# A change to a kernel

A Trainium2 kernel in raw Bass. Each change is traced through the code before it is run; then its result is given, and at the end why.

## The inputs

From the reference program:

~~~python
D_MODEL = 1024
BATCH = 1
SEQ = 128
DEPTH = 2
DEC_BATCH = 1
DEC_SEQ = 256
PAST_LEN = 128
GRID_W = 64
N_EVEN = (DEPTH + 1) // 2
N_ODD = DEPTH // 2
CONV_DIM = 512
CONV_K = 3
POOL_WINDOWS = (2, 4, 8, 16)
N_POOL = 4
POOL_DIM = 512
POOL_GROUP = POOL_DIM // N_POOL
EVEN_IN = 3 * CONV_DIM + POOL_DIM
EVEN_MIX = CONV_DIM + POOL_DIM
N_HEADS = 8
QK_NOPE = 128
QK_ROPE = 64
QK_HEAD = QK_NOPE + QK_ROPE
V_DIM = 128
Q_RANK = 384
KV_RANK = 256
ROPE_THETA = 10000.0
Q_BLOCK = 128
FNET_GROUPS = 4
FNET_GROUP_DIM = 64
FNET_DIM = FNET_GROUPS * FNET_GROUP_DIM
ODD_IN = Q_RANK + KV_RANK + QK_ROPE + FNET_DIM
ODD_MIX = N_HEADS * V_DIM + FNET_DIM
D_FF = 2816
N_EXPERTS = 8
TOP_K = 2
D_FF_EXPERT = 1792
ALPHA = (2 * DEPTH) ** 0.25
BETA = (8 * DEPTH) ** -0.25
LN_EPS = 1e-5
RMS_EPS = 1e-6
kernel_name = "hybrid_diffusion_prefix_trunk_step"
~~~

The reference program's inputs, by name, type and shape:

~~~text
x_prompt: float32 [1, 128, 1024]
x_sample: float32 [1, 256, 1024]
cache_ckv: float32 [1, 1, 128, 256]
cache_kpe: float32 [1, 1, 128, 64]
c: float32 [1, 1024]
c_ctx: float32 [1024]
ada_w: float32 [2, 1024, 6144]
ada_b: float32 [2, 6144]
ln_g: float32 [2, 2, 1024]
ln_b: float32 [2, 2, 1024]
ev_w_in: float32 [1, 1024, 2048]
ev_conv_w: float32 [1, 3, 512]
ev_pool_w: float32 [1, 4, 128, 128]
ev_pool_scale: float32 [1, 512]
ev_w_out: float32 [1, 1024, 1024]
ffn_w_gate: float32 [1, 1024, 2816]
ffn_w_up: float32 [1, 1024, 2816]
ffn_w_down: float32 [1, 2816, 1024]
od_w_in: float32 [1, 1024, 960]
od_q_norm: float32 [1, 384]
od_kv_norm: float32 [1, 256]
od_w_q_b: float32 [1, 384, 1536]
od_w_kv_b: float32 [1, 256, 2048]
od_fnet_w: float32 [1, 256, 256]
od_w_out: float32 [1, 1280, 1024]
moe_router: float32 [1, 1024, 8]
moe_w_gate: float32 [1, 8, 1024, 1792]
moe_w_up: float32 [1, 8, 1024, 1792]
moe_w_down: float32 [1, 8, 1792, 1024]
~~~

## The kernel

This version passes the check below. Parts that the changes do not touch are left out, as marked.

~~~python
from collections import namedtuple
from contextlib import ExitStack
import numpy as np
import concourse.bass as bass
from concourse import mybir
F32 = mybir.dt.float32
F32R = mybir.dt.float32r
I32 = mybir.dt.int32
ALU = mybir.AluOpType
ACT = mybir.ActivationFunctionType
AX = mybir.AxisListType
P = 128
D = 1024
KD = D // P
SEQ, DEC, PAST = 128, 256, 128
TOK = SEQ + DEC
NG = TOK // P
# ... lines 18 to 36 left out
SLOT = 6144
PANEL = SLOT // KD
NPANEL = 6 * D // PANEL
UCOL = 256
UNITS_FF = FF // UCOL
# ... lines 42 to 52 stand in the diff
        self.blocks = {1: EB, 2: 4, 4: 2}[streams]
        self.first = {1: (0,), 2: (0, EB - 4), 4: (0, 2, 4, EB - 2)}[streams]
        self.width = self.blocks * P
        self.gate, self.up, self.turned, self.tokens, self.down = gate, up, turned, tokens, down
    def home(self, b):
        st = max(i for i, f in enumerate(self.first) if f <= b)
        return (b - self.first[st]) * P + st * self.n
# ... lines 60 to 67 left out
PASSES = (
# ... lines 69 to 75 left out
)
NS = len(PASSES)
# ... lines 78 to 85 stand in the diff
PASS_OF = of_rank(lambda p: p)
ROWS_OF = of_rank(lambda p: P if p == NS else sum(b.n for b in PASSES[p][1:] if b))
def columns(parts):
    at, out = 0, {}
# ... lines 90 to 140 left out
        at = 0
# ... lines 142 to 150 left out
        self.n, self.landed = 0, [0] * RING
    def take(self, dmas):
        n, at = self.n, self.n % RING
# ... lines 154 to 158 left out
        self.landed = [a + b for a, b in zip(self.landed, landed)]
class Ring:
    def __init__(self):
        self.landed, self.used, self.units = [0] * 4, [0] * 4, {}
    def unit(self, name, slot, dmas):
        before = self.used[slot]
# ... lines 165 to 169 left out
        self.eng, self.sem, self.n = eng, sem, 0
# ... lines 171 to 178 left out
    for name, at in ((("evin", 0), 3), (("ada", 3), 0), (("evin", 1), 1), (("ada", 4), 2), (("evin", 2), 3),
                     (("ada", 5), 0), (("evin", 3), 1), (("ada", 6), 2), (("ada", 7), 3)):
# ... lines 181 to 183 left out
    for n, at in ((8, 3), (9, 2)):
        r.unit(("ada", n), at, 1)
    before_ff = list(r.used)
    for name, at in ((("ada", 11), 3), (("odin", 0), 1), (("odin", 1), 2), (("ada", 12), 0), (("ada", 13), 0)):
# ... lines 188 to 190 left out
    for name, at in ((("odout", 0), 2), (("ada", 14), 0), (("odout", 1), 1), (("ada", 15), 3)):
# ... lines 192 to 200 left out
def build(nc, x_prompt, x_sample, cache_ckv, cache_kpe, c, c_ctx, ada_w, ada_b, ln_g, ln_b, ev_w_in, ev_conv_w,
# ... lines 202 to 205 left out
    with ctx:
        def sb(name, shape, dt=F32):
            return ctx.enter_context(nc.sbuf_tensor("sb_" + name, shape, dt))
        def sem(name):
            return ctx.enter_context(nc.semaphore(name))
# ... lines 211 to 213 left out
        WR = sb("ring", [P, 4, SLOT])
        ring_at = nc.sbuf_base - 4 * 4 * SLOT
# ... lines 216 to 220 left out
        ht_at = nc.sbuf_base - 4 * KD * TOK
# ... lines 222 to 230 left out
        COLS = sb("cols", [P, NROWS])
# ... lines 232 to 240 left out
        SCR = sb("scratch", [P, SCRATCH])
        scratch_at = nc.sbuf_base - 4 * SCRATCH
        PS = ctx.enter_context(nc.psum_tensor("ps", [P, 8, 512], F32))
# ... lines 244 to 246 left out
        ident = cst("ident")
# ... lines 248 to 254 left out
        ZW, UW = SEQ + DEC + 4, SEQ + DEC + 32
        UX, UB, Z, UP, ICNT, SA, SBB, CV, MIX, PW = carve(
            4 * TOK, 4 * TOK, 4 * ZW, 4 * UW, 4 * TOK, UW, UW, ZW, 8 * TOK, 4 * P)
        r4 = lambda a, n: a.rearrange("p (a n) -> p a n", a=n)
        UX, UB, Z, UP, ICNT, MIX, PW = (r4(a, n) for a, n in
# ... lines 260 to 265 left out
        HX = AS[:, :].rearrange("p (s k n) -> p s k n", s=2, k=KD)
        HOME = SCR[:, 2560:2560 + SLOT]
        (U, KDUP, CK, _, _, KPT, OC, FNW, GT, AT) = carve(
            NG * ODD_IN, 4 * P, KVR, 3 * TOK, 2 * 512, 512, ODD_ROWS.shape[1], 2 * FD, 2 * TOK, 4992)
# ... lines 270 to 275 left out
        QN, QP, RT, KT, VV, PB, PTB = (AT[:, int(a):int(b)] for a, b in zip(cut[:-1], cut[1:]))
        QN, KT, VV, PB, PTB = (r4(a, n) for a, n in ((QN, 2), (KT, 2), (VV, 4), (PB, 2), (PTB, 2)))
        pair_at = [ring_at + 4 * SLOT * PAIR_SLOT[b] for b in range(2)]
        PWS = [nc.alloc_sbuf_tensor_at(f"sb_pair_w{b}", [P, 2, PAIR_W], F32R, offset=pair_at[b]) for b in range(2)]
        QHI = nc.alloc_sbuf_tensor_at("sb_query_hi", [P, 3, TOK], F32R, offset=pair_at[0] + 8 * PAIR_W)
        CHI = nc.alloc_sbuf_tensor_at("sb_latent_hi", [P, 2, 512], F32R, offset=pair_at[1] + 8 * PAIR_W)
        qlo_at = NG * ODD_IN + 4 * P + KVR
        QLO = nc.alloc_sbuf_tensor_at("sb_query_lo", [P, 3, TOK], F32R, offset=scratch_at + 4 * qlo_at)
        CLO = nc.alloc_sbuf_tensor_at("sb_latent_lo", [P, 2, 512], F32R, offset=scratch_at + 4 * (qlo_at + 3 * TOK))
        odc = lambda name: OC[:, ODD[name][0]:ODD[name][0] + ODD[name][1]]
# ... lines 286 to 299 stand in the diff
        XEW = nc.alloc_sbuf_tensor_at("sb_whole_x", [P, D], F32, offset=ht_at + 16 * EW)
        EHW = [nc.alloc_sbuf_tensor_at(f"sb_whole_h{u}", [P, EW], F32, offset=turned_at[u][0]) for u in range(2)]
        second_h = {2: (lg_at + 2048, lg_at + 4096), 4: (lg_at + 2048, lg_at + 3072)}
        EHS2 = {st: [nc.alloc_sbuf_tensor_at(f"sb_second_h{st}{u}", [P, 1024 // st], F32, offset=second_h[st][u]) for u in range(2)]
                for st in (2, 4)}
        XES2 = nc.alloc_sbuf_tensor_at("sb_second_x", [P, 512], F32, offset=stg_at)
        XT2 = nc.alloc_sbuf_tensor_at("sb_second_rows", [P, D], F32, offset=lg_at + 4096)
        EH2 = nc.alloc_sbuf_tensor_at("sb_second_hidden", [P, 512], F32, offset=scratch_at + 4 * (9 * EW + D))
        PIDX = nc.alloc_sbuf_tensor_at("sb_static_rows", [P, 2, 16], I32, offset=scratch_at + 4 * 12960)
        YO2 = nc.alloc_sbuf_tensor_at("sb_second_out", [P, 512], F32, offset=scratch_at + 4 * 12992)
        assert 12992 + 512 <= SCRATCH
        HK = SCR[:, 8 * EW + D:8 * EW + D + NG * D].rearrange("p (g n) -> p g n", g=NG)
        PM = T[:, 0:TOK].rearrange("p (g n) -> p g n", g=NG)
        PM2 = T[:, TOK:2 * TOK].rearrange("p (g n) -> p g n", g=NG)
        YG = WR[:, 0, 0:NG * D].rearrange("p (g n) -> p g n", g=NG)
        OH = XT[:, 0:TOK]
        YV = SCR[:, 8 * EW + D:8 * EW + 3 * D].rearrange("p (v n) -> p v n", v=2)
        TW = MS[:, 700:700 + 3 * NE * NG].rearrange("p (e g c) -> p e g c", e=NE, g=NG)
        ROWW = MS[:, 780:786].rearrange("p (a c) -> p a c", a=3)
        ROWF, ROWG = MS[:, 500:516], MS[:, 516:532]
        landed = [sem(f"landed{s}") for s in range(4)]
        used = [sem(f"used{s}") for s in range(4)]
        names = """sc_pad cst_in rows_in x_in half_in home_in stored lnp_in pw_in icnt_in oddc_in cache_in kvn_in
            fnw_in rout_in out_done kv_out rows_t cols_ready sc_ready mm_a mm_b st_a st_b cols_t cols_done mt_ready
            xt_t ht_a ht_d u_ps u_act u_dve z_pad mix_conv pp_ready pm_ps mix_pool y_ps y_half var_ready sd_ready ln_x
            g_ps up_ps sil ff_h odi_ps odu ssq odn kd_ready odt_ps odt_a rot_ps kpt_ready latent_lo pair_hi pair_lo f1_ps fa f2_ps ft
            f3_ps gt pj_ps pj_a pj_d qrot_ps qp_ready s_ps nmax e_done p_ready pt_ps pt_ready o_ps o_ready
# ... lines 327 to 333 stand in the diff
         xt_t, ht_a, ht_d, u_ps, u_act, u_dve, z_pad, mix_conv, pp_ready, pm_ps, mix_pool, y_ps, y_half, var_ready, sd_ready,
         ln_x, g_ps, up_ps, sil, ff_h, odi_ps, odu, ssq, odn, kd_ready, odt_ps, odt_a, rot_ps, kpt_ready, latent_lo, pair_hi, pair_lo,
         f1_ps, fa, f2_ps, ft, f3_ps, gt, pj_ps, pj_a, pj_d, qrot_ps, qp_ready, s_ps, nmax, e_done, p_ready, pt_ps,
# ... lines 337 to 346 stand in the diff
        FF_FIRST = [pieces.take(2) for _ in range(4)] + [pieces.take(1)]
        ff_n, ff_landed = pieces.n, list(pieces.landed)
# ... lines 349 to 358 stand in the diff
                r = (first + c) % ESLOTS
                total[r] += 32 if kind == "g" else 16
# ... lines 361 to 366 stand in the diff
                return a * p + b
            j, k = p
            return j * a + (a * (NS + k) + b)
        def owner(p, c):
# ... lines 371 to 413 stand in the diff
            return sum(q < p for q in SECOND) if isinstance(p, int) else len(SECOND)
# ... lines 415 to 421 stand in the diff
            if second or p in WHOLE:
                eng.wait_ge(xe_hi, seen(p, 1 + second))
            else:
                eng.wait_ge(xe_done, split_seen(p, 1) + 1)
        def hidden_split(eng, p, u, second):
            if second or p in WHOLE:
                eng.wait_ge(eht_hi, units_seen(p, u, 1 + second))
            else:
                eng.wait_ge(eht_lo, split_seen(p, 2) + (u + 1))
# ... lines 431 to 433 left out
        def spread(p):
            return SPREAD[blocks_of(p)[0].streams]
        def turn_at(p, before):
            return KD + EB if before in WHOLE else KD + spread(before) + 4
        def streams(bank, b, cols, width):
# ... lines 439 to 460 left out
        def wait_unit(eng, name):
            sl, land, _ = ring.units[name]
# ... lines 463 to 476 left out
        def _(sp):
            def free(name):
                sl, _, before = ring.units[name]
# ... lines 480 to 488 left out
            def raw_free(n, more=0):
                if isinstance(n, int) and n < RING:
                    return
                sp.wait_ge(lo_done, n - (RING - 1) + more)
            def gate_up_piece(piece, gate, up, more=0):
                n, at, _ = piece
                raw_free(n, more)
                dst = RAW[:, at, :].rearrange("p (k n) -> p k n", k=2)
                sp.dma_start(dst[:, :, 0:UCOL], gate).then_inc(raw_in[at], 16)
                sp.dma_start(dst[:, :, UCOL:2 * UCOL], up).then_inc(raw_in[at], 16)
            def down_piece(piece, down, free=False):
                n, at, _ = piece
                if not free:
                    raw_free(n)
                sp.dma_start(RAW[:, at, :], down).then_inc(raw_in[at], 16)
# ... lines 504 to 506 left out
            def ff_gate_up(piece, u, c):
                cols = bass.ds(u * UCOL, UCOL)
                gate_up_piece(piece, fg[:, 2 * c:2 * c + 2, cols], fu[:, 2 * c:2 * c + 2, cols], more=int(c == 0))
# ... lines 510 to 521 stand in the diff
                one, rows, cols = bass.ds(e, 1), slice(k * P, (k + 1) * P), slice(u * EW, (u + 1) * EW)
                sp.dma_start(ERAW[:, r, 0:EW], moe_w_gate[0, one, rows, cols].rearrange("e p n -> p (e n)"))\
                    .then_inc(expert_in[r], 16)
                sp.dma_start(ERAW[:, r, EW:2 * EW], moe_w_up[0, one, rows, cols].rearrange("e p n -> p (e n)"))\
                    .then_inc(expert_in[r], 16)
            def expert_down(piece, e, f):
                r = piece.r
                expert_free(piece)
                sp.dma_start(ERAW[:, r, 0:D], moe_w_down[0, bass.ds(e, 1), f * P:(f + 1) * P, :].rearrange("e p n -> p (e n)"))\
                    .then_inc(expert_in[r], 16)
# ... lines 532 to 580 left out
            def pair(i):
                free(("pair", i))
                at, two = PAIR_SLOT[i % 2], slice(2 * i, 2 * i + 2)
                for k in range(3):
                    sp.dma_start(WR[:, at, 256 * k:256 * (k + 1)].rearrange("p (h c) -> p h c", h=2),
                                 qb[:, k, two, 0:NOPE]).then_inc(landed[at], 16)
                    sp.dma_start(WR[:, at, 768 + P * k:768 + P * (k + 1)].rearrange("p (h c) -> p h c", h=2),
                                 qb[:, k, two, NOPE:NOPE + ROPE]).then_inc(landed[at], 16)
                for k in range(2):
                    sp.dma_start(WR[:, at, 1152 + 256 * k:1408 + 256 * k].rearrange("p (h c) -> p h c", h=2),
                                 kvb[:, k, two, 0:NOPE]).then_inc(landed[at], 16)
                    sp.dma_start(WR[:, at, 1664 + 256 * k:1920 + 256 * k].rearrange("p (h c) -> p h c", h=2),
                                 kvb[:, k, two, NOPE:NOPE + VD]).then_inc(landed[at], 16)
# ... lines 594 to 601 left out
            ada(15)
            sp.wait_ge(used[0], ring.used[0])
# ... lines 604 to 611 stand in the diff
            for c in range(ESLOTS, 2 * KD):
                expert_gate_up(e_piece(0, c), 0, c // KD, c % KD)
# ... lines 614 to 630 left out
            more = more_items(sp)
# ... lines 632 to 650 left out
        def _(pool):
# ... lines 652 to 680 left out
            for g, win in enumerate(WINDOWS):
                pool.wait_ge(u_act, g + 1)
                src, width, step, bufs = UP[:, g, :], UW, 1, (SA, SBB)
# ... lines 684 to 776 left out
            more = more_items(pool)
# ... lines 778 to 784 left out
        def _(act):
# ... lines 786 to 832 left out
            for half in range(2):
                act.wait_ge(xt_t, 2 * NG)
                act.wait_ge(cols_done, MIXER_PANELS if half else HALF_PANELS)
                for b in range(4):
                    k = half * 4 + b
                    turned = PS[:, 3 * half + 1:3 * half + NG, b * P:(b + 1) * P]
# ... lines 839 to 855 left out
            def high(piece, used_up):
                n, at, land = piece
# ... lines 858 to 944 left out
            for i in range(NH // 2):
# ... lines 946 to 950 left out
                for cc in range(NC6 + 2):
# ... lines 952 to 959 left out
                    if cc >= 2:
# ... lines 961 to 963 left out
                        nc.scalar.copy(PTB[:, b % 2, 0:n], PS[:, 2 + b % 2, 0:n]).then_inc(pt_ready, 1)
# ... lines 965 to 969 left out
            for q in range(2 * NG):
                g, half = divmod(q, 2)
                act.wait_ge(hkt_ps, q + 1)
                nc.scalar.copy(HK[:, g, half * 512:(half + 1) * 512], PS[:, 1 + q, :]).then_inc(hk, 1)
            act.wait_ge(d_ready, 1)
            nc.scalar.activation(MS[:, 3:6], MS[:, 0:3], ACT.Exp).then_inc(ex_ready, 1)
            def expert_high(piece, kind):
                n, r = piece.n, piece.r
# ... lines 978 to 987 stand in the diff
                b, more_rows = blocks_of(p)
                act.wait_ge(disp_ps, seen(p, 1))
# ... lines 990 to 993 left out
                nc.scalar.copy(dst, two(6 if p == 0 else b.tokens[0])[:, 0:w]).then_inc(xe_hi, 1)
                if more_rows:
                    i, b = SECOND.index(p), more_rows
                    bank, col = b.tokens
                    act.wait_ge(disp_ps, seen(p, 2))
# ... lines 999 to 1030 stand in the diff
                    act.wait_ge(pick_sb, seen(p, 1))
                    scale = ROWG[:, p:p + 1]
                else:
                    act.wait_ge(pick_sb, nth(p, 1, len(SECOND) + 3))
                    scale = ROWW[:, 2, 1:2]
                nc.scalar.activation(YO[:, 0:w], two(b.down[0])[:, 0:w], ACT.Identity, scale=scale).then_inc(ysb, 1)
# ... lines 1037 to 1043 stand in the diff
            def expert_highs(p, lo, hi):
                for c in range(lo, hi):
                    expert_high(e_piece(p, c), FIRST_KINDS[c] if p == 0 else ITEM_KINDS[c])
            def pass_highs(p, before):
                turn = turn_at(p, before)
# ... lines 1049 to 1056 left out
                turn = min(ITEM_N, 2 * KD + EB + spread(p) + 4)
# ... lines 1058 to 1078 left out
            more = more_items(act)
# ... lines 1080 to 1087 left out
        def _(dve):
# ... lines 1089 to 1273 left out
            def low(piece):
                n, at, _ = piece
# ... lines 1276 to 1461 left out
            def expert_low(piece, kind):
                r = piece.r
                if piece.whole:
# ... lines 1465 to 1471 stand in the diff
                    expert_low(e_piece(p, c), FIRST_KINDS[c] if p == 0 else ITEM_KINDS[c])
            def row_of(ps, need, row, weight):
# ... lines 1474 to 1478 left out
            def picked(p):
                b, more_rows = blocks_of(p)
                ps, ps2 = pick_banks(p)
                if isinstance(p, int) and p < NS - 1:
                    row_of(ps, seen(p, 1), ROWF[:, p:p + 1], ROWG[:, p:p + 1])
                    target(b, ROWF[:, p:p + 1], PIDX[:, 1, p:p + 1])
                    V.tensor_copy(PIDX[:, 0, p:p + 1], ROWF[:, p:p + 1]).then_inc(pick_sb, 1)
                else:
                    dve.wait_ge(pick_ps, seen(p, 1))
# ... lines 1488 to 1583 left out
            def x_low(p):
                if p in WHOLE:
                    return
                b = blocks_of(p)[0]
                w = KD * b.n
# ... lines 1589 to 1608 stand in the diff
                b = blocks_of(p)[0]
                dve.wait_ge(eht_hi, units_seen(p, u, 1))
                bank = 6 if (p, u) == (0, 0) else b.turned[0]
                V.tensor_tensor(EHS[u][1][:, 0:b.width], two(bank)[:, 0:b.width], EHS[u][0][:, 0:b.width].bitcast(F32),
                                ALU.subtract).then_inc(eht_lo, 1)
            def pass_lows(p, before):
                after = p + 1 if isinstance(p, int) else (p[0], p[1] + 1)
                turn = turn_at(p, before)
                expert_lows(p, 0, 4)
# ... lines 1618 to 1630 stand in the diff
                x_low(after)
                expert_lows(p, turn, ITEM_N)
# ... lines 1633 to 1657 left out
            more = more_items(dve)
            per = 6
            base = ch.n
# ... lines 1661 to 1712 left out
        def _(pe):
            mm, tr = nc.tensor.matmul, nc.tensor.transpose
# ... lines 1715 to 1993 left out
            for j in range(2):
                cols = slice(f0 + j * P, f0 + (j + 1) * P)
# ... lines 1996 to 2016 left out
            for i in range(NH // 2):
                hi, lo = PWS[i % 2][:, 1, :], PWS[i % 2][:, 0, :]
# ... lines 2019 to 2021 left out
                for q in (2, 0, 1):
                    for k in range(3):
                        w = weights(256 * k + P * q if q < 2 else 768 + P * k, P)
                        _, last = product(PS[:, q, 0:TOK], w, (QHI[:, k, :], QLO[:, k, :]), k == 0, k == 2)
# ... lines 2026 to 2028 left out
                for h in range(2):
                    for k in range(2):
                        _, last = product(PS[:, 3 + h, :], weights(1152 + 256 * k + P * h, P), latents(k, slice(0, 512)), k == 0, k == 1)
                    last.then_inc(pj_ps, 1)
                for kg in range(4):
                    for k in range(2):
                        _, last = product(PS[:, 5 + kg // 2, (kg % 2) * 256:(kg % 2 + 1) * 256],
# ... lines 2036 to 2041 left out
                for cc in range(NC6 + 3):
                    if cc < NC6:
# ... lines 2044 to 2047 left out
                        first = mm(PS[:, cc % 2, 0:k1 - k0], QN[:, h, qt * P:(qt + 1) * P], KT[:, h, k0:k1],
# ... lines 2049 to 2128 left out
            def turn_tokens(p):
                b, more_rows = blocks_of(p)
                pe.wait_ge(x_got, nth(p, 16, 16 * (second_before(p) + (more_rows is not None))))
# ... lines 2132 to 2136 left out
                if more_rows:
                    i, b = SECOND.index(p), more_rows
                    bank, col = b.tokens
# ... lines 2140 to 2142 left out
            def three_products(out, left, right, start, stop):
                (lh, ll), (rh, rl) = left, right
                first = mm(out, lh, rh, start=start, stop=False)
                mm(out, lh, rl, start=False, stop=False)
                return first, mm(out, ll, rh, start=False, stop=stop)
# ... lines 2148 to 2162 stand in the diff
                        f, last = each_stream(streams(bank, b, col, b.width), x[:, cols], rights, k == 0 and col == 0,
                                              k == KD - 1 and (b.gate[0] != b.up[0] or (bank, col) == b.up))
                        first = first or f
                return first, last
            def piece_ready(piece):
                if piece.whole:
                    pe.wait_ge(expert_in[piece.r], piece.land)
                else:
# ... lines 2171 to 2219 stand in the diff
                return each_stream(streams(bank, b, 0, w), h[:, cols], [ERAW[:, r, i * w:(i + 1) * w] for i in range(b.streams)],
                                   start, stop)
# ... lines 2222 to 2261 stand in the diff
                    last = tr(PS[:, bank + j // 4, (j % 4) * P:(j % 4 + 1) * P], EH[:, j * P:(j + 1) * P], ident)
# ... lines 2263 to 2275 stand in the diff
                    turn_hidden(p, 1, False)
                    turn_tokens(after)
# ... lines 2278 to 2306 left out
            more = more_items(pe)
# ... lines 2308 to 2337 left out
~~~

## The check

Each version is built for the chip and then run in the instruction-level simulator with its race detector on. The run must end, and the outputs must be finite and agree with the reference within bounds. A version can fail by a data race, a semaphore race, a deadlock, NaN or inf, wrong values, a read of memory that it has not written, or a refusal by the build. The simulator fills memory that was never written with NaN and refuses most reads of bytes that still belong to an earlier tile.

## Change 1, to the kernel above

~~~diff
--- before.py
+++ after.py
@@ -42,11 +42,11 @@
 EW = FFE // 2
 EHALF = EW // 2
 EB = EW // P
-ESLOTS = 6
+ESLOTS, HSLOTS = 10, 6
 SCRATCH = 13504
 TABLE = 24
 CANDS = 3 * NE
-Piece = namedtuple("Piece", "n r land whole split prior_split")
+Piece = namedtuple("Piece", "n r h land whole split mixed")
 class Rows:
     def __init__(self, streams, start, gate, up, turned, tokens, down):
         self.streams, self.start, self.n = streams, start, P // streams
@@ -78,8 +78,7 @@
 LOOP_RANK = 4
 SECOND = [p for p, (_, _, sec) in enumerate(PASSES) if sec]
 WHOLE = [p for p, (_, b, _) in enumerate(PASSES) if b.streams > 1]
-KEPT = SECOND + WHOLE
-assert not {NS - 1, 0} & set(KEPT)
+assert not {NS - 1, 0} & set(SECOND + WHOLE) and all(p + 1 not in SECOND for p in SECOND)
 SPREAD = {1: 3, 2: 5}
 def of_rank(pick):
     return [pick(next((p for p, x in enumerate(PASSES) if x[0] == r), NS)) for r in range(NE)]
@@ -286,14 +285,15 @@
         dft = lambda name: DC[:, DFT[name][0]:DFT[name][0] + DFT[name][1]]
         ERAW = nc.alloc_sbuf_tensor_at("sb_expert_raw", [P, ESLOTS, 2 * EW], F32, offset=ring_at)
         at = ring_at + 4 * ESLOTS * 2 * EW
-        at += 4 * 2 * EW
-        assert at + 3 * 4 * 4 * EW + 4 * EW <= ring_at + 16 * SLOT
-        split_at = [ht_at] + [at + r * 16 * EW for r in range(3)] + [scratch_at + r * 16 * EW for r in range(2)]
-        EWS = [nc.alloc_sbuf_tensor_at(f"sb_expert_w{r}", [P, 2, 2 * EW], F32R, offset=split_at[r]) for r in range(ESLOTS)]
+        turned_at = ((at, at + 4 * EW), (scratch_at + 4 * (10 * EW + 2 * D), at + 8 * EW))
+        at += 12 * EW
+        high_at = [ht_at, ht_at + 8 * EW, scratch_at, scratch_at + 8 * EW, at, at + 8 * EW]
+        assert at + 16 * EW <= ring_at + 16 * SLOT
+        EHI = [nc.alloc_sbuf_tensor_at(f"sb_expert_hi{h}", [P, 2 * EW], F32R, offset=high_at[h]) for h in range(HSLOTS)]
+        ELO = [nc.alloc_sbuf_tensor_at(f"sb_expert_lo{r}", [P, 2 * EW], F32R, offset=ring_at + r * 8 * EW) for r in range(ESLOTS)]
         XES = nc.alloc_sbuf_tensor_at("sb_expert_x", [P, 2, D], F32R, offset=ht_at + 16 * EW)
         assert 4 * EW + 2 * D <= KD * TOK + 3 * D
         (_, XT, EH, _, YO, _, POSA, MS) = carve(2 * 4 * EW, D, EW, EW, D, D, NE * NG, 900)
-        turned_at = ((at - 8 * EW, at - 4 * EW), (scratch_at + 4 * (10 * EW + 2 * D), at + 3 * 16 * EW))
         EHS = [[nc.alloc_sbuf_tensor_at(f"sb_expert_h{u}{part}", [P, EW], F32R, offset=turned_at[u][part]) for part in range(2)]
                for u in range(2)]
         lg_at = gb_at + 8 * D
@@ -327,7 +327,7 @@
             lg_ps first_hot hkt_ps hk d_ready ex_ready m_ready pos_ps tab_ready pos_ready
             gu_ps esil eh t_ps yd ysb sums_room gates_back one_hot_ready y_gated comb_ps mp_ready disp_ps xe_done h_stored y_stored pick_ps pick_sb x_got rows_zero gate_passed y_full mean_ready sq_ready
             gates_t gates_out x_full hi_done lo_done w_used hx_hi hx_lo fh_hi fh_lo xe_hi eht_hi eht_lo
-            e_hi e_lo e_used dve_chain act_chain pool_chain""".split()
+            e_hi e_lo e_used second_used dve_chain act_chain pool_chain""".split()
         s = {n: sem(n) for n in names}
         (sc_pad, cst_in, rows_in, x_in, half_in, home_in, stored, lnp_in, pw_in, icnt_in, oddc_in, cache_in, kvn_in,
          fnw_in, rout_in, out_done, kv_out, rows_t, cols_ready, sc_ready, mm_a, mm_b, st_a, st_b, cols_t, cols_done, mt_ready,
@@ -337,10 +337,9 @@
          pt_ready, o_ps, o_ready, lg_ps, first_hot, hkt_ps, hk, d_ready, ex_ready, m_ready, pos_ps, tab_ready, pos_ready,
          gu_ps, esil, eh, t_ps, yd, ysb, sums_room, gates_back, one_hot_ready, y_gated, comb_ps, mp_ready, disp_ps, xe_done, h_stored, y_stored, pick_ps, pick_sb, x_got,
          rows_zero, gate_passed, y_full, mean_ready, sq_ready, gates_t, gates_out, x_full, hi_done, lo_done, w_used, hx_hi, hx_lo, fh_hi, fh_lo, xe_hi, eht_hi, eht_lo,
-         e_hi, e_lo, e_used, dve_chain, act_chain, pool_chain) = (s[n] for n in names)
+         e_hi, e_lo, e_used, second_used, dve_chain, act_chain, pool_chain) = (s[n] for n in names)
         y_got = [sem(f"y_got{g}") for g in range(NG)]
         raw_in = [sem(f"raw_in{r}") for r in range(RING)]
-        expert_in = [sem(f"expert_in{r}") for r in range(ESLOTS)]
         ring, ring_before_ff = plan()
         FF_ITERS = (UNITS_FF - 1) // 2
         pieces = Pieces()
@@ -349,10 +348,12 @@
         FF_UNIT_LANDED = [32 if (r - ff_n) % RING < 4 else 16 for r in range(RING)]
         pieces.skip(RING * (UNITS_FF - 1), [(UNITS_FF - 1) * v for v in FF_UNIT_LANDED])
         FF_LAST = pieces.take(1)
+        expert_in = [sem(f"expert_in{r}") for r in range(ESLOTS - 4)] + raw_in[:4]
+        EXPERT_BASE = [0] * (ESLOTS - 4) + pieces.landed[:4]
         FIRST_KINDS = "g" * KD + "g" * KD + "d" * EB
         ITEM_KINDS = "g" * KD + "d" * EB + "g" * KD + "d" * EB
         FIRST_N, ITEM_N = len(FIRST_KINDS), len(ITEM_KINDS)
-        assert ITEM_N % ESLOTS == 0
+        assert ITEM_N % ESLOTS == ITEM_N % HSLOTS == 0
         def landings(kinds, first):
             total, out = [0] * ESLOTS, []
             for c, kind in enumerate(kinds):
@@ -361,6 +362,8 @@
                 out.append(total[r])
             return out, total
         FIRST_LANDS, FIRST_TOTAL = landings(FIRST_KINDS, 0)
+        FIRST_LANDS = [v + EXPERT_BASE[c % ESLOTS] for c, v in enumerate(FIRST_LANDS)]
+        FIRST_TOTAL = [v + base for v, base in zip(FIRST_TOTAL, EXPERT_BASE)]
         ITEM_LANDS, ITEM_TOTAL = landings(ITEM_KINDS, FIRST_N)
         def nth(p, a, b=0):
             if isinstance(p, int):
@@ -371,43 +374,29 @@
             if not isinstance(p, int):
                 return p
             return p - 1 if p and KD <= c < KD + EB else p
-        def split_before(p, c):
+        def before_of(passes, p, c):
+            n = 0
+            for q in passes:
+                if not isinstance(p, int) or p > q + 1:
+                    n += ITEM_N
+                elif p == q:
+                    n += sum(owner(q, d) == q for d in range(c))
+                elif p == q + 1:
+                    n += ITEM_N - EB + sum(owner(p, d) == q for d in range(c))
+            return n
+        def e_piece(p, c):
             if p == 0:
-                return c
-            whole = 0
-            for q in WHOLE:
-                if not isinstance(p, int) or p > q + 1:
-                    whole += ITEM_N
-                elif p == q:
-                    whole += sum(owner(q, d) == q for d in range(c))
-                elif p == q + 1:
-                    whole += ITEM_N - EB + sum(owner(p, d) == q for d in range(c))
-            return nth(p, ITEM_N, FIRST_N + c - ITEM_N - whole)
-        def piece_before(p, c):
-            if c >= ESLOTS:
-                return p, c - ESLOTS
-            if isinstance(p, int):
-                return p - 1, c - ESLOTS + (FIRST_N if p == 1 else ITEM_N)
-            return (p[0], p[1] - 1), c - ESLOTS + ITEM_N
-        def e_piece(p, c):
-            prior = None
-            if p != 0 or c >= ESLOTS:
-                q, d = piece_before(p, c)
-                if owner(q, d) not in KEPT:
-                    prior = split_before(q, d)
-            if p == 0:
-                return Piece(c, c % ESLOTS, FIRST_LANDS[c], False, c, prior)
-            r = (FIRST_N + c) % ESLOTS
-            return Piece(nth(p, ITEM_N, FIRST_N + c - ITEM_N), r,
-                         nth(p, ITEM_TOTAL[r], FIRST_TOTAL[r] + ITEM_LANDS[c] - ITEM_TOTAL[r]),
-                         owner(p, c) in WHOLE, split_before(p, c), prior)
+                return Piece(c, c % ESLOTS, c % HSLOTS, FIRST_LANDS[c], False, c, None)
+            r, n = (FIRST_N + c) % ESLOTS, nth(p, ITEM_N, FIRST_N + c - ITEM_N)
+            return Piece(n, r, (FIRST_N + c) % HSLOTS, nth(p, ITEM_TOTAL[r], FIRST_TOTAL[r] + ITEM_LANDS[c] - ITEM_TOTAL[r]),
+                         owner(p, c) in WHOLE, n - before_of(WHOLE, p, c),
+                         before_of(SECOND, p, c) if owner(p, c) in SECOND else None)
         def e_last(more, c):
-            r = (FIRST_N + c) % ESLOTS
+            r, p = (FIRST_N + c) % ESLOTS, (more, 0)
+            n = nth(p, ITEM_N, FIRST_N + c - ITEM_N)
             lands = landings("d" * EB, FIRST_N)[0][c]
-            p = (more, 0)
-            q, d = piece_before(p, c)
-            return Piece(nth(p, ITEM_N, FIRST_N + c - ITEM_N), r, nth(p, ITEM_TOTAL[r], FIRST_TOTAL[r] + lands - ITEM_TOTAL[r]),
-                         False, split_before(p, c), split_before(q, d))
+            return Piece(n, r, (FIRST_N + c) % HSLOTS, nth(p, ITEM_TOTAL[r], FIRST_TOTAL[r] + lands - ITEM_TOTAL[r]),
+                         False, n - before_of(WHOLE, p, c), None)
         def blocks_of(p):
             return PASSES[p][1:] if isinstance(p, int) and p < NS else (full(), None)
         def second_before(p):
@@ -415,7 +404,8 @@
         def seen(p, second=0):
             return nth(p, 1, second_before(p) + second)
         def units_seen(p, u, second=0):
-            return nth(p, 2, 2 * second_before(p) + u * (2 if blocks_of(p)[1] else 1) + second)
+            both = blocks_of(p)[1]
+            return nth(p, 2, 2 * second_before(p) + u * (2 if both else 1) + (3 - second if both and second else second))
         def split_seen(p, a):
             return nth(p, a, -a * sum(q < p if isinstance(p, int) else True for q in WHOLE))
         def tokens_split(eng, p, second):
@@ -510,12 +500,8 @@
             def ff_down(piece, u, b):
                 down_piece(piece, fd[:, bass.ds(u, 1), b, :])
             def expert_free(piece):
-                if isinstance(piece.n, int) and piece.n < ESLOTS:
-                    return
-                if piece.prior_split is None:
+                if not (isinstance(piece.n, int) and piece.n < ESLOTS):
                     sp.wait_ge(e_used, piece.n - (ESLOTS - 1))
-                else:
-                    sp.wait_ge(e_lo, piece.prior_split + 1)
             def expert_gate_up(piece, e, u, k):
                 r = piece.r
                 expert_free(piece)
@@ -604,8 +590,11 @@
             for c in range(3):
                 expert_gate_up(e_piece(0, c), 0, 0, c)
             sp.wait_ge(used[1], ring.used[1])
-            for c in range(3, ESLOTS):
+            for c in range(3, 6):
                 expert_gate_up(e_piece(0, c), 0, 0, c)
+            sp.wait_ge(used[2], ring.used[2])
+            for c in range(6, ESLOTS):
+                expert_gate_up(e_piece(0, c), 0, c // KD, c % KD)
             for g in range(NG):
                 sp.wait_ge(hk, 2 * (g + 1))
                 sp.dma_start(token_rows[g * P:(g + 1) * P, :], HK[:, g, :]).then_inc(h_stored, 16)
@@ -978,10 +967,10 @@
                 if piece.whole:
                     return
                 act.wait_ge(expert_in[r], piece.land)
-                if not (isinstance(n, int) and n < ESLOTS):
-                    act.wait_ge(e_used, n - (ESLOTS - 1))
+                if not (isinstance(n, int) and n < HSLOTS):
+                    act.wait_ge(e_used, n - (HSLOTS - 1))
                 w = 2 * EW if kind == "g" else D
-                nc.scalar.copy(EWS[r][:, 0, 0:w], ERAW[:, r, 0:w]).then_inc(e_hi, 1)
+                nc.scalar.copy(EHI[piece.h][:, 0:w], ERAW[:, r, 0:w]).then_inc(e_hi, 1)
             def two(bank):
                 return PS[:, bank:bank + 2, :].rearrange("p a n -> p (a n)")
             def x_high(p):
@@ -999,32 +988,31 @@
                     nc.scalar.copy(XES2[:, 0:KD * b.n], PS[:, bank, col:col + KD * b.n]).then_inc(xe_hi, 1)
             def gate_silu(p, u):
                 b, more_rows = blocks_of(p)
+                if more_rows:
+                    bank, col = more_rows.gate
+                    act.wait_ge(gu_ps, units_seen(p, u, 2))
+                    nc.scalar.activation(EH2[:, 0:more_rows.width], PS[:, bank, col:col + more_rows.width], ACT.Silu).then_inc(esil, 1)
                 act.wait_ge(gu_ps, units_seen(p, u, 1))
                 if b.streams == 1:
                     dst, src = EH.rearrange("p (a n) -> p a n", a=2), PS[:, 0:2, 0:EHALF]
                 else:
                     dst, src = EH[:, 0:b.width], PS[:, b.gate[0], 0:b.width]
                 nc.scalar.activation(dst, src, ACT.Silu).then_inc(esil, 1)
-                if more_rows:
-                    i, b = SECOND.index(p), more_rows
-                    bank, col = b.gate
-                    act.wait_ge(gu_ps, units_seen(p, u, 2))
-                    nc.scalar.activation(EH2[:, 0:b.width], PS[:, bank, col:col + b.width], ACT.Silu).then_inc(esil, 1)
             def h_high(p, u):
                 b, more_rows = blocks_of(p)
+                if more_rows:
+                    bank, col = more_rows.turned
+                    act.wait_ge(t_ps, units_seen(p, u, 2))
+                    nc.scalar.copy(EHS2[more_rows.streams][u][:, 0:more_rows.width], PS[:, bank, col:col + more_rows.width])\
+                        .then_inc(eht_hi, 1)
                 act.wait_ge(t_ps, units_seen(p, u, 1))
                 bank = 6 if (p, u) == (0, 0) else b.turned[0]
                 dst = EHW[u][:, 0:b.width] if p in WHOLE else EHS[u][0][:, 0:b.width]
                 nc.scalar.copy(dst, two(bank)[:, 0:b.width]).then_inc(eht_hi, 1)
-                if more_rows:
-                    i, b = SECOND.index(p), more_rows
-                    bank, col = b.turned
-                    act.wait_ge(t_ps, units_seen(p, u, 2))
-                    nc.scalar.copy(EHS2[b.streams][u][:, 0:b.width], PS[:, bank, col:col + b.width]).then_inc(eht_hi, 1)
             def y_out(p):
                 b, more_rows = blocks_of(p)
                 w = D // b.streams
-                act.wait_ge(yd, seen(p, 1))
+                act.wait_ge(yd, seen(p, 2 if more_rows else 1))
                 if p != 0:
                     act.wait_ge(y_stored, nth(p, 16, 16 * second_before(p)))
                 if isinstance(p, int) and p < NS - 1:
@@ -1037,7 +1025,7 @@
                 if more_rows:
                     i, b = SECOND.index(p), more_rows
                     w = D // b.streams
-                    act.wait_ge(yd, seen(p, 2))
+                    act.wait_ge(yd, seen(p, 1))
                     act.wait_ge(pick_sb, seen(p, 2))
                     nc.scalar.activation(YO2[:, 0:w], PS[:, b.down[0], 0:w], ACT.Identity, scale=ROWG[:, NS + i:NS + i + 1])\
                         .then_inc(ysb, 1)
@@ -1465,7 +1453,9 @@
                     return
                 w = 2 * EW if kind == "g" else D
                 dve.wait_ge(e_hi, piece.split + 1)
-                V.tensor_tensor(EWS[r][:, 1, 0:w], ERAW[:, r, 0:w], EWS[r][:, 0, 0:w].bitcast(F32), ALU.subtract)\
+                if piece.mixed is not None:
+                    dve.wait_ge(second_used, piece.mixed + 1)
+                V.tensor_tensor(ELO[r][:, 0:w], ERAW[:, r, 0:w], EHI[piece.h][:, 0:w].bitcast(F32), ALU.subtract)\
                     .then_inc(e_lo, 1)
             def expert_lows(p, lo, hi):
                 for c in range(lo, hi):
@@ -1589,20 +1579,19 @@
                 dve.wait_ge(xe_hi, seen(p, 1))
                 V.tensor_tensor(XES[:, 1, 0:w], two(6 if p == 0 else b.tokens[0])[:, 0:w], XES[:, 0, 0:w].bitcast(F32),
                                 ALU.subtract).then_inc(xe_done, 1)
+            def second_hidden(p, u):
+                b = blocks_of(p)[1]
+                bank, col = b.up
+                dve.wait_ge(esil, units_seen(p, u, 2))
+                V.tensor_tensor(EH2[:, 0:b.width], EH2[:, 0:b.width], PS[:, bank, col:col + b.width], ALU.mult).then_inc(eh, 1)
             def hidden(p, u):
-                b, more_rows = blocks_of(p)
+                b = blocks_of(p)[0]
                 dve.wait_ge(esil, units_seen(p, u, 1))
                 if b.streams == 1:
                     V.tensor_tensor(EH.rearrange("p (a n) -> p a n", a=2), EH.rearrange("p (a n) -> p a n", a=2),
                                     PS[:, 2:4, 0:EHALF], ALU.mult).then_inc(eh, 1)
                 else:
                     V.tensor_tensor(EH[:, 0:b.width], EH[:, 0:b.width], PS[:, b.up[0], 0:b.width], ALU.mult).then_inc(eh, 1)
-                if more_rows:
-                    i, b = SECOND.index(p), more_rows
-                    bank, col = b.up
-                    dve.wait_ge(esil, units_seen(p, u, 2))
-                    V.tensor_tensor(EH2[:, 0:b.width], EH2[:, 0:b.width], PS[:, bank, col:col + b.width], ALU.mult)\
-                        .then_inc(eh, 1)
             def h_low(p, u):
                 if p in WHOLE:
                     return
@@ -1618,13 +1607,23 @@
                 if p == 1:
                     left_over()
                 select(after)
-                expert_lows(p, 4, KD + 4)
+                expert_lows(p, 4, KD)
+                if p in SECOND:
+                    second_hidden(p, 0)
+                expert_lows(p, KD, KD + 4)
                 hidden(p, 0)
                 expert_lows(p, KD + 4, turn)
                 h_low(p, 0)
                 picked(after)
-                expert_lows(p, turn, 2 * KD + EB + 4)
-                hidden(p, 1)
+                expert_lows(p, turn, 2 * KD + EB)
+                if p in SECOND:
+                    second_hidden(p, 1)
+                    expert_lows(p, 2 * KD + EB, 2 * KD + EB + 2)
+                    hidden(p, 1)
+                    expert_lows(p, 2 * KD + EB + 2, 2 * KD + EB + 4)
+                else:
+                    expert_lows(p, 2 * KD + EB, 2 * KD + EB + 4)
+                    hidden(p, 1)
                 turn = min(ITEM_N, 2 * KD + EB + spread(p) + 4)
                 expert_lows(p, 2 * KD + EB + 4, turn)
                 h_low(p, 1)
@@ -2148,15 +2147,15 @@
             def each_stream(outs, left, rights, start, stop):
                 made = [mm(out, left, right, start=start, stop=stop) for out, right in zip(outs, rights)]
                 return made[0], made[-1]
-            def gate_up_block(b, x, r, k):
-                first = None
+            def gate_up_block(b, x, piece, k):
+                first, r, hi = None, piece.r, piece.h
                 cols = slice(k * b.n, (k + 1) * b.n)
                 for bank, col, lo in (*b.gate, 0), (*b.up, EW):
                     if b.streams == 1:
                         for h in range(2):
                             half_cols = slice(lo + h * EHALF, lo + (h + 1) * EHALF)
                             f, last = three_products(PS[:, bank + h, 0:EHALF], (x[:, 0, cols], x[:, 1, cols]),
-                                                     (EWS[r][:, 0, half_cols], EWS[r][:, 1, half_cols]), k == 0, k == KD - 1)
+                                                     (EHI[hi][:, half_cols], ELO[r][:, half_cols]), k == 0, k == KD - 1)
                             first = first or f
                     else:
                         rights = [ERAW[:, r, lo + f * P:lo + f * P + b.width] for f in b.first]
@@ -2171,49 +2170,55 @@
                     pe.wait_ge(e_lo, piece.split + 1)
             def gate_up(p, c0, u, owed):
                 b, more_rows = blocks_of(p)
-                if u == 0:
-                    tokens_split(pe, p, 0)
-                    if p != 0:
-                        before = p - 1 if isinstance(p, int) else (p[0], p[1] - 1)
-                        hidden_split(pe, before, 1, 0)
-                        if before in SECOND:
-                            hidden_split(pe, before, 1, 1)
-                elif p == 0:
-                    pe.wait_ge(eh, 1)
-                else:
-                    hidden_split(pe, p, 0, 0)
-                    pe.wait_ge(pick_sb, seen(p + 1, 1 + (p + 1 in SECOND)) if isinstance(p, int) else seen((p[0], p[1] + 1), 1))
                 x = XEW if p in WHOLE else XES
                 def primary(k):
+                    if k == 0 and u == 0:
+                        tokens_split(pe, p, 0)
+                        if p != 0:
+                            before = p - 1 if isinstance(p, int) else (p[0], p[1] - 1)
+                            hidden_split(pe, before, 1, 0)
+                            if before in SECOND:
+                                hidden_split(pe, before, 1, 1)
+                    elif k == 0 and p == 0:
+                        pe.wait_ge(eh, 1)
+                    elif k == 0:
+                        hidden_split(pe, p, 0, 0)
+                        pe.wait_ge(pick_sb, seen(p + 1, 1 + (p + 1 in SECOND)) if isinstance(p, int) else seen((p[0], p[1] + 1), 1))
                     piece = e_piece(p, c0 + k)
                     piece_ready(piece)
-                    first, last = gate_up_block(b, x, piece.r, k)
-                    if owed and k == 0:
+                    first, last = gate_up_block(b, x, piece, k)
+                    if owed and k == 0 and not more_rows:
                         first.then_inc(e_used, 1)
-                    if k == KD - 1:
-                        last.then_inc(gu_ps, 1)
-                    elif not more_rows:
-                        last.then_inc(e_used, 1)
+                    if more_rows and k == KD // 2:
+                        first.then_inc(gu_ps, 1)
+                    last.then_inc(gu_ps if k == KD - 1 else e_used, 1)
                 def secondary(k):
                     if k == 0 and u == 0:
                         tokens_split(pe, p, 1)
                     elif k == 0:
                         hidden_split(pe, p, 0, 1)
-                    _, last = gate_up_block(more_rows, XES2, e_piece(p, c0 + k).r, k)
-                    last.then_inc(gu_ps if k == KD - 1 else e_used, 1)
+                    piece = e_piece(p, c0 + k)
+                    pe.wait_ge(expert_in[piece.r], piece.land)
+                    first, last = gate_up_block(more_rows, XES2, piece, k)
+                    if owed and k == 0:
+                        first.then_inc(e_used, 1)
+                    last.then_inc(second_used, 1)
+                ahead = 4 if more_rows else 0
+                for k in range(ahead):
+                    secondary(k)
                 for k in range(0, KD, 2):
                     primary(k)
                     primary(k + 1)
-                    if more_rows:
-                        secondary(k)
-                        secondary(k + 1)
-            def down_block(b, h, col, r, start, stop):
-                bank, cols = b.down[0], slice(col, col + b.n)
+                    if more_rows and k + ahead < KD:
+                        secondary(k + ahead)
+                        secondary(k + ahead + 1)
+            def down_block(b, h, col, piece, start, stop):
+                bank, cols, r, hi = b.down[0], slice(col, col + b.n), piece.r, piece.h
                 if b.streams == 1:
                     for q in range(2):
                         out_cols = slice(q * 512, (q + 1) * 512)
                         f, last = three_products(PS[:, bank + q, :], (h[0][:, cols], h[1][:, cols]),
-                                                 (EWS[r][:, 0, out_cols], EWS[r][:, 1, out_cols]), start, stop)
+                                                 (EHI[hi][:, out_cols], ELO[r][:, out_cols]), start, stop)
                         first = f if q == 0 else first
                     return first, last
                 w = D // b.streams
@@ -2222,40 +2227,48 @@
             def down(p, u, pieces, between, owed=True):
                 b, more_rows = blocks_of(p)
                 first_of, last_of = (u == 0), (u == 1)
-                hidden_split(pe, p, u, 0)
                 if u == 0 and p != 0:
                     pe.wait_ge(ysb, seen(p))
                 h = EHW[u] if p in WHOLE else EHS[u]
                 def primary(j):
                     piece_ready(pieces[j])
-                    first, last = down_block(b, h, b.home(j), pieces[j].r, first_of and j == 0, last_of and j == EB - 1)
-                    if owed and j == 0:
+                    first, last = down_block(b, h, b.home(j), pieces[j], first_of and j == 0, last_of and j == EB - 1)
+                    if owed and j == 0 and not more_rows:
                         first.then_inc(e_used, 1)
-                    if last_of and j == EB - 1:
-                        last.then_inc(yd, 1)
-                    elif not more_rows:
-                        last.then_inc(e_used, 1)
+                    if more_rows and last_of and j == spread(p):
+                        first.then_inc(yd, 1)
+                    last.then_inc(yd if last_of and j == EB - 1 else e_used, 1)
                 def secondary(j):
                     if j == 0:
                         hidden_split(pe, p, u, 1)
-                    _, last = down_block(more_rows, EHS2[more_rows.streams][u], more_rows.home(j), pieces[j].r,
-                                         first_of and j == 0, last_of and j == EB - 1)
-                    last.then_inc(yd if last_of and j == EB - 1 else e_used, 1)
+                        if u == 0:
+                            pe.wait_ge(eh, units_seen(p, 1, 2))
+                    pe.wait_ge(expert_in[pieces[j].r], pieces[j].land)
+                    first, last = down_block(more_rows, EHS2[more_rows.streams][u], more_rows.home(j), pieces[j],
+                                             first_of and j == 0, last_of and j == EB - 1)
+                    if owed and j == 0:
+                        first.then_inc(e_used, 1)
+                    last.then_inc(second_used, 1)
+                if more_rows:
+                    for j in range(4):
+                        secondary(j)
+                hidden_split(pe, p, u, 0)
                 for j in range(spread(p)):
                     primary(j)
                 between()
                 if more_rows:
-                    for j in range(spread(p)):
+                    for j in range(4, EB):
                         secondary(j)
-                for j in range(spread(p), EB, 2):
-                    pair = range(j, min(j + 2, EB))
-                    for i in pair:
-                        primary(i)
-                    if more_rows:
-                        for i in pair:
-                            secondary(i)
+                for j in range(spread(p), EB):
+                    primary(j)
             def turn_hidden(p, u, owed):
                 b, more_rows = blocks_of(p)
+                if more_rows:
+                    bank, col = more_rows.turned
+                    pe.wait_ge(eh, units_seen(p, u, 2))
+                    for j in range(more_rows.blocks):
+                        last = tr(PS[:, bank, col + j * P:col + (j + 1) * P], EH2[:, j * P:(j + 1) * P], ident)
+                    last.then_inc(t_ps, 1)
                 pe.wait_ge(eh, units_seen(p, u, 1))
                 bank = 6 if (p, u) == (0, 0) else b.turned[0]
                 for j in range(b.blocks):
@@ -2263,13 +2276,6 @@
                     if owed and j == 0:
                         last.then_inc(e_used, 1)
                 last.then_inc(t_ps, 1)
-                if more_rows:
-                    i, b = SECOND.index(p), more_rows
-                    bank, col = b.turned
-                    pe.wait_ge(eh, units_seen(p, u, 2))
-                    for j in range(b.blocks):
-                        last = tr(PS[:, bank, col + j * P:col + (j + 1) * P], EH2[:, j * P:(j + 1) * P], ident)
-                    last.then_inc(t_ps, 1)
             def pass_products(p, before):
                 after = p + 1 if isinstance(p, int) else (p[0], p[1] + 1)
                 def turns():
~~~

### Trace

1. Hunks in order.
- Constants: `ESLOTS, HSLOTS = 10, 6`; `Piece` gains `h` and `mixed`; the assert now forbids adjacent SECOND passes.
- Buffers: `turned_at` moves; `EWS` becomes `EHI` (6 high tiles) and `ELO` (10 low tiles on the bytes of `ERAW`).
- Semaphores: `second_used` is added; `expert_in` is six new ones plus `raw_in[:4]`, with `EXPERT_BASE`.
- Counts: `before_of`, `e_piece`, `e_last`; `units_seen` puts the second block first.
- SP: `expert_free` waits on `e_used` only; the first loads reach ten pieces behind `used[2]`.
- ACT: `expert_high` uses `HSLOTS`; second silu and second copy go first; `y_out` counts swap.
- DVE: `expert_low` writes in place behind `second_used`; `second_hidden` is separate and earlier.
- PE: secondaries run four pieces ahead in `gate_up` and `down`; `turn_hidden` does the second block first.

2. Space. EW = 896, EB = 7. The ring is 4*6144*4 = 98304 bytes. Ten raw slots of 7168 take 71680. Turned tiles sit at 71680, 75264 and 78848, each 3584 long, ending at 82432 (`at += 12 * EW` gives 10752). High tiles 4 and 5 occupy 82432..96768, and the assert holds (96768 <= 98304). High tiles 0 and 1 fill ht_at..+14336, and `XES` starts at exactly `ht_at + 16 * EW`. High tiles 2 and 3 take scratch floats 0..3583, inside the reserved `2*4*EW`. No overlap.

3. First loads. Pieces 0..2 end at 21504, inside ring slot 0. Pieces 3..5 end at 43008, inside slots 0 and 1. Pieces 6..9 end at 71680, inside slots 1 and 2 (limit 73728), behind `sp.wait_ge(used[2], ring.used[2])`. Pieces 8, 9 use `c // KD` = 1, `c % KD` = 0, 1, and the next loop starts at 10. Slot 3 is written only by ACT's high and turned copies. Those follow the `hk` copies, which wait for PE's `hkt_ps`; the PE order around ada(15) is left out, but the old splits 2 and 3 lay in the same slot with the same start.

4. Landing counts. FIRST_N = 23, ITEM_N = 30; 30 % 10 = 30 % 6 = 0, so slots are the same in each pass. `FIRST_TOTAL` carries the base and later lands are offsets from it. Does `pieces.landed` hold everything posted on `raw_in[0..3]`? `FF_FIRST`, the skip and `FF_LAST = pieces.take(1)` all precede it. FF waits on these semaphores finish long before, since SP has waited for `used` counts of odout. No older wait can be met by a new increment.

5. Raw slot reuse. Piece n loads after `e_used >= n - 9`, so piece n-10 is used. ACT's read precedes `e_hi`, DVE's in-place write follows it and gives `e_lo`, and PE waits for that before the use. The high tile waits `n - 5`, the same number as before. Both chains close. The in-place subtract has the same start and elements for input and output, so no element is overwritten before being read.

6. Does the in-place low destroy raw bytes the secondary still needs? `second_used` rises once per piece: 8 + 8 + 7 in pass q, then 7 in q+1 after eight unrelated gate pieces. `before_of` for c = 8 of q+1 gives 30-7 = 23 plus 0, so the wait is 24, the first piece of that down. For c = 15 in q it excludes the seven pieces owned by q-1 and gives 8. `mixed` agrees with PE order.

7. PE `gate_up` in a SECOND pass runs s0..s3, p0, p1, s4, s5, p2, p3, s6, s7, p4..p7. Each secondary precedes its primary. `e_used`: the owed one is on s0's first product, then one per primary except p7, whose last gives `gu_ps`. The other `gu_ps` is on p4's first product, after s7. The Trainium skill (TensorE) states that matmuls start and complete in program order, so that increment covers the second block. Second means base+1, primary base+2: `3 - second` yields 1 for 2 and 2 for 1. `esil`, `eh`, `t_ps`, `eht_hi` all increment second first, on ACT, DVE and PE alike.

8. Deadlock in the first half? Low 4 needs s4, after p1, which needs lows 0 and 1. Low 7 needs s7, after p3. `second_hidden(p, 0)` needs p4's start, so low 4, already issued. If ACT has put highs up to piece 11 before silu (those lines are partly left out), high 11 asks `e_used >= 6`, p5 done, which needs only low 5. No cycle.

9. Pass after a SECOND one: `down(before, 1)` issues s0..s3 (pieces 8..11), p0..p2, `between`, s4..s6, p3. Lows 8..11 need s0..s3. Lows 12..14 need s4..s6, after `between`, whose turns need `eh`, issued earlier by `hidden(p, 0)`. ACT's high 14 asks for 9 used, piece 8. Closed.

10. Second half: s0 of `down(p, 0)` waits `eh` for unit 1's second block, which DVE issues after low 22. Lows 23, 24 need s0, s1, and `hidden(p, 1)` follows. Lows 27..29 need s4..s6 after `between`, which waits for both `eh` values and x_got; `picked(after)` was issued in the first half. High 29 asks 24 used, met by p0. Closed.

11. Early `down` secondaries open an accumulation group before `turn_hidden(p, 1)`. Could the transposes clear its bits? For the second block's transposes, that needs second.turned and second.down in one bank. In the passing order the down products followed that transpose with a wait only for unit 0's copy, so ACT's read of unit 1's turn would have raced there. They are therefore in different banks. The down bank may share gate/up's, and `pe.wait_ge(eh, units_seen(p, 1, 2))` covers ACT's and DVE's reads. `ysb` is still waited before the first secondary.

12. Second gate products no longer stand behind `tokens_split(pe, p, 0)`, `hidden_split(before, 1, 0)` or `pick_sb`. Does any of those reads use a secondary bank? The PASSES bank table and `pick_banks` are left out. The old code left primary and second groups mutually unordered (ACT read primary gates during second products), so the primary's gate, up and turned banks are distinct from the second's written alongside. For tokens and picks the printed lines neither show nor exclude sharing. This stays a residual risk.

13. `yd`: in a SECOND pass the second block's increment is on primary(spread)'s first product, after s6; spread 3 or 5 is below 6, so it never meets the last one. `y_out` waits 2, then 1. The semaphore total rises by one; it cannot be formed fully.

14. Every count and order followed closes. The riskiest new access is the in-place `ELO[r]` write over raw weights, closed by `dve.wait_ge(second_used, piece.mixed + 1)`. The open point is the bank use of step 12, which would show as a data race. The forecast is a pass.

Verdict before the run: it passes the check (chance of passing: 75 in 100).

### Result

The version failed with a data race.

~~~text
RaceCondition: Single-core race (core 0)
WRITE(sb_ring) without proper synchronization with prior op READ(sb_expert_lo0_65) which is PE instruction #5208, but this WRITE is only synchronized with PE instructions through #5206. The current op is SDMA packets on HWDGE queue of SP (qSPDynamicHW) engines 0,1,2,3,4,5,6,7,8,9,10,11,12,13,14,15 (#552 on engine 0).
Prior Instruction I-11511 :  PE Matmult out=[dt.float32@ps_set+2048:[[4096, 128], [1, 512]]] in=[dt.float32r@sb_expert_lo0_65_set:[[1792, 128], [1, 512]], dt.float32r@sb_expert_h00_76_set+512:[[896, 128], [1, 128]]] start_tensor_calc=False stop_tensor_calc=False tile_size=(128, 128) tile_position=(0, 0) 
Current Instruction I-1934 :  SP DMACopy wait:S[y_stored]>=R[SP_tmp_1931] out=[dt.float32@sb_ring_set:[[24576, 128], [1, 1024]]] in=[dt.float32@expert_sums_set:[[1024, 128], [1, 1024]]] queue=qSPDynamicHW mode=Copy oob_is_err=True cce_op=AluOpType.bypass single_packet=False ant_dge_precooked=True  update:S[y_got0]+=16
~~~

## Trying a fix

The prior op is PE #5208. Its output starts at element 2048 (bank 4), with operands `sb_expert_lo0` and unit 0's `EHS` at column 512: block j = 4 of `down(p, 0)`, piece c = 27, raw slot (23 + 27) % 10 = 0. The current op is SP's copy of `expert_sums` into `YG`, `WR[:, 0, 0:NG * D]`, which covers 12288 bytes, raw slots 0 and 1. Counting from the last pass, `e_last(more, 6)` is piece 36. Its `expert_free` waits for 27 uses, ending with piece 26, whose last product is #5206. The line `offset=ring_at + r * 8 * EW` for `ELO` set this off: PE now reads those bytes until pieces 27 and 28 are used, and the final seven loads take only slots 3 to 9. Before, split products read `EWS` there. The copy's left-out waits likely cover only that. SP needs a later use count before the copy. The final load is the last printed place ahead of it, so its wait asks for 30 uses.

~~~diff
--- before.py
+++ after.py
@@ -47,5 +47,5 @@
 TABLE = 24
 CANDS = 3 * NE
-Piece = namedtuple("Piece", "n r h land whole split mixed")
+Piece = namedtuple("Piece", "n r h land whole split mixed ahead", defaults=(ESLOTS - 1,))
 class Rows:
     def __init__(self, streams, start, gate, up, turned, tokens, down):
@@ -397,5 +397,5 @@
             lands = landings("d" * EB, FIRST_N)[0][c]
             return Piece(n, r, (FIRST_N + c) % HSLOTS, nth(p, ITEM_TOTAL[r], FIRST_TOTAL[r] + lands - ITEM_TOTAL[r]),
-                         False, n - before_of(WHOLE, p, c), None)
+                         False, n - before_of(WHOLE, p, c), None, EB - 1 if c == EB - 1 else ESLOTS - 1)
         def blocks_of(p):
             return PASSES[p][1:] if isinstance(p, int) and p < NS else (full(), None)
@@ -502,5 +502,5 @@
             def expert_free(piece):
                 if not (isinstance(piece.n, int) and piece.n < ESLOTS):
-                    sp.wait_ge(e_used, piece.n - (ESLOTS - 1))
+                    sp.wait_ge(e_used, piece.n - piece.ahead)
             def expert_gate_up(piece, e, u, k):
                 r = piece.r
~~~

The last load now waits for 36 - 6 = 30 uses, so pieces 27 and 28 have been read before SP reaches the copy. The 30th use is the last block of `down(p, 0)`, which needs no later piece, so no cycle should form. The other loads keep ten slots. The risk is in the left-out tail: the copy might precede the last load, or another late write might meet a moved high or low tile. Chance of passing: 80 in 100.

The patched version passed the check.

The run confirms that the later use count orders the `expert_sums` copy behind PE's reads; the patched version was not run on a chip. It cures the fault but adds order: slots 0 and 1 need 29 uses, while the wait asks for 30, and it holds back a load whose own slot 9 is free after 27. That load gives up overlap with blocks 4 to 6. That the copy follows this load was a guess at left-out lines, which the pass supports.

## Why change 1 failed

The rule is in the Trainium skill's architecture page: engines run in parallel and are ordered only by semaphores. SP's program order puts the copy behind SP's own waits, so those waits must reach the last reader of the bytes. A wait made for slot reuse counts only as far as the slots that are reloaded; the last use of a slot that gets no further piece must be reached by some other wait, or by a later count in the same one. Before the change, PE's split products read `EWS`, which lay outside the bytes of `YG`. A chip would be exposed too, since the DMA may replace weights that PE still has to read (not run).

The trace in hindsight. Step 2 went wrong: "No overlap" compared the new expert tiles with each other and with `XES`, but not with the older views of the ring, of which `YG` is printed. Step 5 closed only reuse by later pieces, so no step asked what orders the `YG` load once slots 0 and 1 get no further piece. Step 14 named the wrong riskiest access, and "Every count and order followed closes" left this one unfollowed.

Step 3 is also false in "Slot 3 is written only by ACT's high and turned copies": DVE's `h_low` writes `EHS[u][1]`, and unit 0's part lies at ring byte 75264, in slot 3. Its remark that the old splits 2 and 3 lay in the same slot is inexact too: split 2 started at ring byte 64512, in slot 2, and only its end reached slot 3. Step 12's bank doubt is not what the message reports, and the patched version passed with those banks unchanged.

To carry over. When a change makes a staging buffer also the operand of another engine, list every older view of those bytes, and check that each later write into them, by a DMA or by an engine, is ordered after the new reader's last use as well as the old readers'.
